# A change to a kernel

A Trainium2 kernel in raw Bass. Each change is traced through the code before it is run; then its result is given, and at the end why.

## The inputs

From the reference program:

~~~python
D_MODEL = 1024
BATCH = 1
SEQ = 512
DEPTH = 2
N_MEM = 256
XA_HEADS = 4
XA_HD = D_MODEL // XA_HEADS
W_A = D_MODEL
H_A = 8
HD_A = W_A // H_A
CONV_A = 4
C_RG = 8.0
W_B = D_MODEL // 2
POOL_WINDOWS = (2, 4, 8, 16)
G_B = len(POOL_WINDOWS)
HD_B = W_B // G_B
IN_AB = 2 * W_A + W_B
OUT_AB = W_A + W_B
CONV_C = 31
D_FF = 3 * D_MODEL
CONV_F = 3
EPS = 1e-6
N_EVEN = (DEPTH + 1) // 2
N_ODD = DEPTH // 2
DEPTH_2 = 1
GRID_W = 64
HEAD_DIM = 64
RWKV_HEADS = 8
RWKV_WIDTH = RWKV_HEADS * HEAD_DIM
DECAY_RANK = 64
ICLR_RANK = 64
GATE_RANK = 128
NA_HEADS = 8
NA_WIDTH = NA_HEADS * HEAD_DIM
NA_MAX_WIN_ROWS = 8
NA_WIN_COLS = 16
N_GROUPS = 4
EXPERTS_PER_GROUP = 8
N_EXPERTS = N_GROUPS * EXPERTS_PER_GROUP
D_EXPERT = 256
TOP_K_IN_GROUP = 2
RMS_EPS = 1e-6
GN_EPS = 64e-5
NEG_INF = -1e30
RWKV_COLS = 3 * RWKV_WIDTH + 2 * DECAY_RANK + 2 * ICLR_RANK + GATE_RANK
NA_COLS = 3 * NA_WIDTH
GATE_COLS = 2 * D_MODEL
IN_COLS = RWKV_COLS + NA_COLS + GATE_COLS
def setup_inputs(seed=0):
    out = dict(first_inputs(seed))
    for name, value in second_inputs(seed + 1).items():
        if name != "x":
            out[name + "_2"] = value
    return out
def setup_inputs(seed=0):
    import zlib
    import numpy as np
    out = dict(_drawn_inputs(seed))
    spreads = {}
    factors = {'a_gate_x_b': 4.694,
     'a_gate_a_b': 8.0,
     'c_b_pw1': 3.386,
     'c_ln_b': 3.149,
     'xa_norm': 4.07,
     'xa_mem_norm': 2.908,
     'lnx_g_2': 2.937,
     'lnx_b_2': 6.447,
     'q_gain_2': 8.0,
     'k_gain_2': 8.0,
     'rpb_2': 7.654,
     'b_gate_2': 8.0,
     'b_router_group_2': 46.943,
     'b_router_expert_2': 3.135}
    for name, (base, spread) in spreads.items():
        noise = np.random.default_rng([zlib.crc32(name.encode()), seed]).standard_normal(out[name].shape)
        drawn = base * np.exp(spread * noise) if base else spread * noise
        out[name] = __import__('jax').numpy.asarray(drawn.astype(out[name].dtype))
    for name, factor in factors.items():
        out[name] = (out[name] * factor).astype(out[name].dtype)
    return out
~~~

## The kernel

This version passes the check below. Parts that the changes do not touch are left out, as marked.

~~~python
import itertools
import math
from contextlib import ExitStack
import numpy as np
import concourse.bass as bass
from concourse import mybir
F32 = mybir.dt.float32
F32R = mybir.dt.float32r
U8 = mybir.dt.uint8
U32 = mybir.dt.uint32
ALU = mybir.AluOpType
ACT = mybir.ActivationFunctionType
AX_X = mybir.AxisListType.X
P = 128
D = 1024
S = 512
# ... lines 17 to 32 left out
N_EXPERTS = N_GROUPS * PER_GROUP
D_EXPERT = 256
CHUNK = 64
CAP = 64
SPARE = 2 * S // CAP
BLOCKS = N_EXPERTS + SPARE
PAIRS = BLOCKS // 2
WIDE, ROWS_AHEAD = 4, 3
LOADS_FIRST = 7
NO_ROW = 1 << 16
LEVELS = 6
QUARTER = 32
C_GROUPS = 5
def _vector_names():
    names = [("ab_norm", "ab_norm", 0), ("a_conv_b", "a_conv_b", 0), ("gx_b", "a_gate_x_b", 0),
             ("ga_b", "a_gate_a_b", 0), ("lam", "a_lambda", 0), ("bg_b", "b_group_b", 0),
             ("b_scale", "b_scale", 0), ("c_norm", "c_norm", 0), ("c_b1", "c_b_pw1", 0),
             ("c_dw_b", "c_dw_b", 0), ("c_ln_g", "c_ln_g", 0), ("c_ln_b", "c_ln_b", 0),
             ("c_b2", "c_b_pw2", 0)]
    for l in range(DEPTH):
# ... lines 53 to 64 left out
    at, n = {}, 0
    for key, _, _ in _vector_names():
        at[key] = n
# ... lines 68 to 70 left out
        at[key] = n
        n += taps * width // P
    for key in ("q_gain", "k_gain"):
        at[key] = n
# ... lines 75 to 103 left out
    first = np.clip(col - WIN_COLS // 2, 0, GRID_W - WIN_COLS)
    return (col[None, :] >= first[:, None]) & (col[None, :] < first[:, None] + WIN_COLS)
def _consts():
# ... lines 107 to 114 left out
    c["ones"] = np.ones((P, P))
# ... lines 116 to 126 left out
def _expert_consts():
    p = np.arange(P)
    c = {"before_less_one": (p[:, None] < p[None, :]) - 1.0, "one32": np.ones((P, 32)),
# ... lines 130 to 133 left out
         "pick": p[:, None] + P * np.arange(8)[None, :] - float(NO_ROW),
         "place": np.broadcast_to(np.arange(CAP), (P, CAP)), "block_id": np.broadcast_to(np.arange(BLOCKS), (P, BLOCKS)),
         "tile_seg": np.broadcast_to(np.arange(P) % 4 != 0, (P, P))}
# ... lines 137 to 155 left out
    at, n = {}, 0
    for k, v in arrays.items():
        at[k] = (n, v.shape[1])
        n += v.shape[1]
    return at, n
class Line:
    counting = True
    def __init__(self, sem, step=1):
        self.sem, self.step, self.count, self.value = sem, step, 0, {}
    def mark(self, *event):
        self.count += self.step
        assert self.value.get(event, self.count) == self.count, event
        self.value[event] = self.count
        return self.sem, self.step
    def at(self, *event):
        return self.sem, (self.value.get(event, self.step) if Line.counting else self.value[event])
    def now(self):
        return self.sem, self.count
class Counting:
    def matmul(self, *args, **kw):
        return self
# ... lines 177 to 179 left out
    def then_inc(self, *args):
        return self
    def wait_ge(self, *args):
        return self
def build(nc, stream, vectors, consts, rconsts, x_in, mem_in, gates_w, group_w, lora_w,
# ... lines 185 to 192 left out
    fill = itertools.count()
# ... lines 194 to 209 left out
    bank = [stack.enter_context(nc.psum_tensor(f"bank{i}", [P, S], F32)) for i in range(8)]
    def const(name):
        a, n = c_at[name]
        return cst[:, a:a + n]
# ... lines 214 to 288 left out
    STAGES = 6
# ... lines 290 to 414 left out
    pe_e, act_e, dve_e = line("pe_experts"), line("act_experts"), line("dve_experts")
    pool_e = line("pool_experts")
# ... lines 417 to 439 left out
        first = 0 if n < mixers_at else mixers_at
# ... lines 441 to 468 left out
    def matmul(T, out_ap, lhsT, rhs, first=True, last=True):
        return T.matmul(out_ap, lhsT, rhs, start=first, stop=last, skip_group_check=True)
# ... lines 471 to 474 left out
    def project(T, n, cols, c, acts, tiles, b, done, event, ready=None, width=S, rest=None):
# ... lines 476 to 486 left out
    def stt(V, out_ap, in0, scalar, in1, op0, op1):
        return V.scalar_tensor_tensor(out=out_ap, in0=in0, scalar=scalar, in1=in1, op0=op0, op1=op1)
    def ts(V, out_ap, a, s1, s2, op0, op1=None):
        return V.tensor_scalar(out_ap, a, s1, None, op0) if s2 is None else V.tensor_scalar(out_ap, a, s1, s2, op0, op1)
# ... lines 491 to 522 left out
    def dve_norm_tile(V, i, j, x_ready):
        V.wait_ge(*x_ready)
        if i == 6:
            V.wait_ge(*act_norm.at(7, "hi", j))
            stt(V, xg_of(7)[1][:, j, :], x[:, j, :], both_gains[:, j:j + 1], xg_of(7)[0][:, j, :].bitcast(F32),
                ALU.mult, ALU.subtract).then_inc(*dve_norm.mark(7, "lo", j))
        elif NORMS[i] is not None:
            V.wait_ge(*act_norm.at(i, "hi", j))
            stt(V, xg_of(i)[1][:, j, :], x[:, j, :], vcol(NORMS[i], j), xg_of(i)[0][:, j, :].bitcast(F32),
                ALU.mult, ALU.subtract).then_inc(*dve_norm.mark(i, "lo", j))
    def pool_norm_sums(G, i, beside=None):
# ... lines 534 to 554 left out
    def pe_norm_sums(T, i):
# ... lines 556 to 558 left out
        matmul(T, bank[7][:, :], const("ones"), square_sum_of(i), True, False)
        T.wait_ge(*act_norm.at(i, "square", KT - 1))
        matmul(T, bank[7][:, :], const("ones"), square[:, (KT - 1) % 2, :], False, True).then_inc(
            *pe_norm.mark(i, "sum"))
    def act_norm_root(A, i):
        A.wait_ge(*pe_norm.at(i, "sum"))
        A.activation(root[:, :], bank[7][:, :], ACT.Sqrt, scale=1.0 / D, bias=const("eps")).then_inc(
# ... lines 566 to 571 left out
    def pe_out(T, units, cols, acts, tiles, done, tag, i=None, ready=None, opened=None, after=None):
# ... lines 573 to 597 left out
    def dve_out(V, units, cols, done, added, tag, i=None, bias=None, beside=None, after=None, taken=0):
        for u, n in enumerate(units):
# ... lines 600 to 603 left out
            for c in range(cols // P):
# ... lines 605 to 608 left out
                else:
                    stt(V, x[:, j, :], held(*tag, j)[:, :], vcol(bias, j), x[:, j, :], ALU.add, ALU.add).then_inc(
# ... lines 611 to 615 left out
        if i is not None and i not in (6, 8):
            dve_norm_rstd(V, i)
    def units_of(name, n, first=0):
# ... lines 619 to 816 left out
    def dve_decay(V):
        V.wait_ge(*vec_load.at("vectors"))
        ts(V, decay_n, vec[:, col["lam"]:col["lam"] + KT], -1.0, None, ALU.mult).then_inc(*dve_ab.mark("n"))
# ... lines 820 to 822 left out
        ts(V, decay_s, decay_e, 2.0, None, ALU.add).then_inc(*dve_ab.mark("d0"))
# ... lines 824 to 830 left out
        ts(V, decay_e, decay_q, 1.0 / 17, 1.0 / 15, ALU.mult, ALU.add).then_inc(*dve_ab.mark("d4"))
        for k in (13, 11, 9, 7, 5, 3, 1):
# ... lines 833 to 835 left out
            ts(V, decay_e, decay_e, 1.0 / k, None, ALU.add).then_inc(*dve_ab.mark("series_add", k))
        V.wait_ge(*dve_ab.now())
        V.tensor_tensor(decay_e, decay_e, decay_s, ALU.mult).then_inc(*dve_ab.mark("d5"))
        ts(V, decay_n, decay_n, 0.0, None, ALU.max).then_inc(*dve_ab.mark("d6"))
        V.wait_ge(*dve_ab.now())
        stt(V, decay_e, decay_e, 2.0, decay_n, ALU.mult, ALU.add).then_inc(*dve_ab.mark("d7"))
        V.wait_ge(*dve_ab.now())
        ts(V, decay_pos, decay_e, 8.0, None, ALU.mult).then_inc(*dve_ab.mark("decay_pos"))
        ts(V, decay_neg, decay_e, -8.0, None, ALU.mult).then_inc(*dve_ab.mark("decay_neg"))
    def dve_mixer(V):
        def head(h):
# ... lines 847 to 852 left out
            for k in range(CONV_A - 1):
# ... lines 854 to 856 left out
                stt(V, ab_xr[:, i, s:], ab_zr[:, i, 0:S - s], ab_tap(h)(k), ab_xr[:, i, s:], ALU.mult,
# ... lines 858 to 871 left out
        def pool(g):
            u = src = pool_u[g]
            for st in range(g + 1):
                dst = pool_scratch[g][(g - st) % 2]
                sh = 1 << st
                V.wait_ge(*dve_ab.now())
                V.tensor_tensor(dst[:, sh:], src[:, sh:], src[:, 0:S - sh], ALU.add).then_inc(
                    *dve_ab.mark("sum", g, st))
                V.tensor_copy(dst[:, 0:sh], src[:, 0:sh]).then_inc(*dve_ab.mark("head", g, st))
                src = dst
            V.wait_ge(*dve_ab.now())
            V.tensor_tensor(ab_tmp[2][:, 0:16], src[:, 0:16], const(f"pool{g}"), ALU.mult).then_inc(
                *dve_ab.mark("first", g))
            V.wait_ge(*dve_ab.now())
            stt(V, src, src, 1.0 / POOL_WINDOWS[g], u, ALU.mult, ALU.subtract).then_inc(*dve_ab.mark("mean", g))
# ... lines 887 to 889 left out
        def grouped(*gs):
            for g in gs:
                V.wait_ge(*pe_ab.at("group", g))
                ts(V, ab_tmp[g % 2][:, :], held("group", g)[:, :], vcol("bg_b", g), vcol("b_scale", g), ALU.add,
# ... lines 894 to 898 left out
        def multipliers(mine):
            for h in mine:
# ... lines 901 to 905 left out
                stt(V, ab_mult[h], ab_tmp[2][:, :], 1.0, ab_mult[h], ALU.add, ALU.mult).then_inc(
# ... lines 907 to 1031 left out
    def dve_memory(V, u):
        m = xa[0]
        for k in (2 * u, 2 * u + 1):
            V.wait_ge(*act_xa.at(0, "m_hi", k))
            stt(V, m["m_lo"][:, k, :], xa_mem[:, k % 2, :], vcol("xa_mem_norm0", k),
# ... lines 1037 to 1063 left out
    def pe_xa_begin(T):
        b = take_bank(T, ("mem_sum",), act_xa, "m_root")
        T.wait_ge(*pool_xa.at("mem_sum", KT - 1))
        matmul(T, b[:, 0:N_MEM], const("ones"), xa[0]["sum"][:, :]).then_inc(*pe_xa.mark("mem_sum"))
        pe_keys(T, 0, 0, 1)
    def act_xa_begin(A):
        act_take(A, place[("wk0", 0)])
        A.wait_ge(*pe_xa.at("mem_sum"))
        A.activation(xa_m_rstd[:, :], held("mem_sum")[:, 0:N_MEM], ACT.Sqrt, scale=1.0 / D,
                     bias=const("eps")).then_inc(*act_xa.mark("m_root"))
# ... lines 1074 to 1087 left out
    def pe_xa_stage(T, l):
        m, i = xa[l], xa_norm_before(l)
        if l == 0:
            b = take_bank(T, ("m_col",), dve_xa, "m_col")
            T.wait_ge(*dve_xa.at("m_rstd"))
            for t in range(2):
                mm = matmul(T, b[:, t:t + 1], xa_m_rstd[0:1, t * P:(t + 1) * P], const("ident")[0:1, 0:1])
# ... lines 1095 to 1126 left out
        for h in range(XA_HEADS):
# ... lines 1128 to 1143 left out
            for pair in range(2):
                T.wait_ge(*dve_xa.at(l, "p", h, pair, 1))
                for u in range(2):
                    for t in range(2):
                        qt = 2 * pair + u
                        mm = T.transpose(b_t[t][:, qt * P:(qt + 1) * P], m["p"][:, pair, u, t * P:(t + 1) * P],
                                         const("ident"))
# ... lines 1151 to 1194 left out
    def dve_xa_stage(V, l):
# ... lines 1196 to 1212 left out
        for h in range(XA_HEADS):
            dve_take(V, place[(f"wv{l}", h)])
            for pair in range(2):
# ... lines 1216 to 1220 left out
                ts(V, st[:, 2:4], st[:, 0:2], -XA_HD ** -0.5, None, ALU.mult).then_inc(*dve_xa.mark(l, "top", h, pair))
            for pair in range(2):
# ... lines 1223 to 1226 left out
                for u in range(2):
                    ts(V, m["p"][:, pair, u, :], m["p"][:, pair, u, :], st[:, 6 + u:7 + u], None,
                       ALU.mult).then_inc(*dve_xa.mark(l, "p", h, pair, u))
            for t in range(2):
# ... lines 1231 to 1233 left out
                ts(V, m["v"][:, h % 2, t, :], held(l, "v", h, t)[:, 0:2 * P], xa_m_col[:, t:t + 1], None,
# ... lines 1235 to 1291 left out
    def dve_ffn(V, l):
# ... lines 1293 to 1297 left out
        for p in range(3):
            for j in range(KT):
# ... lines 1300 to 1305 left out
                for k in range(CONV_F - 1):
# ... lines 1307 to 1309 left out
                    stt(V, m["g"][:, s, sh:], m["z"][:, s, 0:S - sh], f_tap(l, ch)(k), m["g"][:, s, sh:], ALU.mult,
# ... lines 1311 to 1343 left out
    def pe_conformer(T):
# ... lines 1345 to 1350 left out
        def mean(j):
            T.wait_ge(*dve_c.at("h", j))
            matmul(T, bank[7][:, :], const("ones"), c_h[:, j, :], j == 0, j == KT - 1).then_inc(*pe_c.mark("mean", j))
# ... lines 1354 to 1375 left out
        for j in range(KT):
            T.wait_ge(*act_c.at("square", j))
            matmul(T, b[:, :], const("ones"), square[:, j % 2, :], j == 0, j == KT - 1).then_inc(*pe_c.mark("var", j))
# ... lines 1379 to 1381 left out
    def act_conformer(A):
# ... lines 1383 to 1409 left out
        A.activation(c_mu[:, :], held("c_var")[:, :], ACT.Sqrt, scale=1.0 / D, bias=const("eps")).then_inc(
# ... lines 1411 to 1418 left out
    def dve_conformer(V):
# ... lines 1420 to 1439 left out
        def pointwise(j):
            i = j % 2
            dve_take(V, place[("pw1", j)])
            if j == 0:
                for k in range(KT):
                    V.wait_ge(*act_xa.at(1, "m_hi", k))
                    stt(V, xa[1]["m_lo"][:, k, :], c_mem[:, k, :], vcol("xa_mem_norm1", k),
# ... lines 1447 to 1456 left out
        for j in range(KT):
# ... lines 1458 to 1461 left out
            stt(V, c_t1[:, i, :], c_t1[:, i, :], vcol("c_b1", j), c_t2[:, i, :], ALU.add, ALU.mult).then_inc(
                *dve_c.mark("glu", j))
            V.wait_ge(*act_c.at("last_tap", j))
            for k in range(CONV_C - 1 - 4 * C_GROUPS):
                s = CONV_C - 1 - k
                V.wait_ge(*dve_c.now())
                stt(V, c_h[:, j, s:], c_t1[:, i, 0:S - s], c_tap(j)(k), c_h[:, j, s:], ALU.mult, ALU.add).then_inc(
# ... lines 1469 to 1488 left out
        for j in range(KT + 1):
            if j < KT:
                stt(V, c_h[:, j, :], c_h[:, j, :], vcol("c_ln_g", j), c_inv[:, :], ALU.mult, ALU.mult).then_inc(
# ... lines 1492 to 1499 left out
    def pe_final(T):
        b = take_bank(T, ("gained",), dve_final, "sum")
        T.wait_ge(*pool_norm.at(7, "sum", KT - 2))
        matmul(T, b[:, :], const("ones"), gained_sum, True, False)
        T.wait_ge(*act_norm.at(7, "square", KT - 1))
        matmul(T, b[:, :], const("ones"), gained[(KT - 1) % 2], False, True).then_inc(*pe_norm.mark(7, "sum"))
    def act_final(A):
        A.wait_ge(*act_norm.at(6, "root"))
        A.activation(square[:, 0, :], root[:, :], ACT.Square, scale=float(np.sqrt(D * EPS))).then_inc(
# ... lines 1509 to 1511 left out
    def dve_final_norm(V):
# ... lines 1513 to 1518 left out
        for j in range(KT):
# ... lines 1520 to 1522 left out
            stt(V, x[:, j, :], x[:, j, :], vcol("final", j), root[:, :], ALU.mult, ALU.mult).then_inc(
# ... lines 1524 to 1565 left out
    def pe_second(T, first):
# ... lines 1567 to 1572 left out
        for t in range(4):
            mm = matmul(T, b[:, t:t + 1], rstd[0:1, t * P:(t + 1) * P], const("ident")[0:1, 0:1])
# ... lines 1575 to 1587 left out
        def qk_sum(t, c):
            b = take_bank(T, ("qk_sum", t, c), act_p, "qk_root", t, c)
            T.wait_ge(*act_p.at("qk_square", t, c))
            matmul(T, b[:, :], const("head_ones"), square[:, c, :]).then_inc(*pe_p.mark("qk_sum", t, c))
# ... lines 1592 to 1607 left out
    def act_second(A, first):
# ... lines 1609 to 1623 left out
        def qk_root(t, c):
# ... lines 1625 to 1627 left out
            A.activation(root[:, :], held("qk_sum", t, c)[:, :], ACT.Sqrt, scale=1.0 / HEAD,
                         bias=const("eps")).then_inc(*act_p.mark("qk_root", t, c))
# ... lines 1630 to 1650 left out
    def dve_second(V, first):
# ... lines 1652 to 1655 left out
        ts(V, p_mu0[:, :], p_mu0[:, :], -1.0, 1.0, ALU.mult, ALU.add).then_inc(*dve_p.mark("mu0"))
        ts(V, p_gain8[:, :], vcol("q_gain"), HEAD ** -0.5, None, ALU.mult).then_inc(*dve_p.mark("gain8"))
        V.wait_ge(*x_spilled[0].at("x"))
        for s, (name, u, c, mu) in enumerate(p_shifts):
            dst, z = shift_target(s), p_shift[:, s % 2, :]
# ... lines 1661 to 1667 left out
            stt(V, dst[:, 1:], z[:, 0:S - 1], vcol("mu_prev", mu), dst[:, 1:], ALU.mult, ALU.add).then_inc(
                *dve_p.mark("previous", s))
            V.wait_ge(*dve_p.now())
            stt(V, dst[:, 0:S - 1], z[:, 1:], vcol("mu_next", mu), dst[:, 0:S - 1], ALU.mult, ALU.add).then_inc(
# ... lines 1672 to 1675 left out
        for u in range(2):
            dve_take(V, place[("na_v", u)])
            for t in range(4):
# ... lines 1679 to 1681 left out
                ts(V, p_stage[:, i % STAGES, 0:2 * P], held("nav", u, t)[:, 0:2 * P], p_rcol[:, t:t + 1], None,
                   ALU.mult).then_inc(*dve_p.mark("out", i))
        def qk_out(t, c):
            i = P_QK + 2 * t + c
            dst = p_stage[:, i % STAGES, :]
# ... lines 1687 to 1689 left out
            stt(V, dst, dst, p_gain8[:, :] if c == 0 else vcol("k_gain"), square[:, c, :], ALU.mult,
# ... lines 1691 to 1701 left out
        for m in range(2 * KT):
# ... lines 1703 to 1711 left out
            if m == FIRST_AT:
# ... lines 1713 to 1715 left out
                ts(V, rw_omka[:, :], vec[:, col["k_a"]:col["k_a"] + 4], -1.0, 1.0, ALU.mult, ALU.add).then_inc(
# ... lines 1717 to 1767 left out
    def repeated(ap, n):
        return ap.unsqueeze(1).to_broadcast([P, n, HEAD])
    def blocks(b, n):
# ... lines 1771 to 1885 left out
        first = quarter(0)
# ... lines 1887 to 1906 left out
    def pe_parts(T):
# ... lines 1908 to 1913 left out
        def head_sums(T, b, squares):
            for i in range(4):
                mm = matmul(T, b[:, 2 * i:2 * i + 2], squares[:, i * P:(i + 1) * P], const("head_ones")[:, 0:P:HEAD])
            return mm
        def spread(T, b, columns):
            for i in range(4):
                for e in range(2):
                    mm = matmul(T, b[half_rows(e), i * P:(i + 1) * P],
                                columns[:, 2 * i + e:2 * i + e + 1].to_broadcast([P, HEAD]), const("ident"))
            return mm
        def key(t):
# ... lines 1925 to 1931 left out
            for i in range(4):
                mm = T.transpose(b[:, i * P:(i + 1) * P], rkv_of(t)[2][:, i * P:(i + 1) * P], const("ident"))
# ... lines 1934 to 1940 left out
        def direction(t, d):
# ... lines 1942 to 1954 left out
            for i in range(4):
                mm = T.transpose(b[:, i * P:(i + 1) * P], A_[:, i * P:(i + 1) * P], const("ident"))
# ... lines 1957 to 1997 left out
            for l in range(1, LEVELS):
# ... lines 1999 to 2008 left out
                if l == 3 or l == 4:
# ... lines 2010 to 2012 left out
                    for i in range(4):
                        mm = T.transpose(b[:, i * P:(i + 1) * P], src[:, i * P:(i + 1) * P], const("ident"))
# ... lines 2015 to 2091 left out
        def tail(t):
# ... lines 2093 to 2097 left out
            matmul(T, b[:, :], const("head_ones"), rw_tail[:, 0, :]).then_inc(*pe_tail.mark("sum", t))
            b = take_bank(T, ("tail_bonus", t), dve_tail, "bonus", t)
            T.wait_ge(*dve_tail.at("rk", t))
            matmul(T, b[:, :], const("head_ones"), rw_ksum[:, t % 2, :]).then_inc(*pe_tail.mark("bonus", t))
# ... lines 2102 to 2119 left out
        def attention():
            for u in range(8):
# ... lines 2122 to 2134 left out
                for k in range(4):
                    b = take_bank(T, ("na_t", u, k), act_na, "pT", u, k)
                    for i in na_order:
                        if k == 0:
                            T.wait_ge(*dve_na.at("p", u, i))
                        mm = T.transpose(b[:, i * P:(i + 1) * P], na_score[:, i, k * P:(k + 1) * P], const("ident"))
# ... lines 2141 to 2160 left out
    def act_parts(A):
# ... lines 2162 to 2169 left out
        def key(t):
# ... lines 2171 to 2174 left out
            A.activation(kk_root, held("kk", t)[:, 0:8], ACT.Sqrt, scale=1.0, bias=const("kk_eps")).then_inc(
# ... lines 2176 to 2181 left out
        def direction(t, d):
# ... lines 2183 to 2233 left out
            for l in range(1, LEVELS):
                A.wait_ge(*by_pe.at("U", t, l))
                A.activation(one["U"][:, :, :], blocks(held("U", t, d, l), 8), ACT.Copy).then_inc(*done.mark("U", t, l))
# ... lines 2237 to 2267 left out
        def tail(t):
# ... lines 2269 to 2279 left out
            A.activation(tail_root, held("tail_var", t)[:, 0:8], ACT.Sqrt, scale=1.0 / HEAD,
                         bias=const("gn_eps")).then_inc(*act_tail.mark("root", t))
# ... lines 2282 to 2323 left out
    def dve_parts(V):
        def quarter(t):
            return [key(t)] + [direction(t, d) for d in range(2)]
        def key(t):
            V.wait_ge(*rkv_load[t % 3][1].at(t))
            ts(V, rw_kk[:, :], rkv_of(t)[1], vcol("k_k", t), None, ALU.mult).then_inc(*dve_kk.mark("k", t))
# ... lines 2330 to 2337 left out
        def direction(t, d):
# ... lines 2339 to 2350 left out
            ts(V, t0, t0, -float(np.exp(-0.5)), None, ALU.mult).then_inc(*done.mark("lw", t))
# ... lines 2352 to 2358 left out
            ts(V, Kh, t1, vcol("k_a", t), rw_omka[:, t:t + 1], ALU.mult, ALU.add).then_inc(*done.mark("kd0", t))
# ... lines 2360 to 2362 left out
            V.tensor_tensor(t3, t2, t0, ALU.subtract).then_inc(*done.mark("before", t))
# ... lines 2364 to 2366 left out
            total = by_chunk(t2)[:, :, CHUNK - 1:CHUNK].to_broadcast([P, 8, CHUNK])
# ... lines 2368 to 2379 left out
            stt(V, A_, A_, -1.0, kk, ALU.mult, ALU.mult).then_inc(*done.mark("A", t))
# ... lines 2381 to 2390 left out
            for q in range(2):
                V.wait_ge(*by_pe.at("AB", t, q))
                V.copy_predicated(one["X"][:, fours(q), :], repeated(rw_masks[:, low, :], 4),
                                  blocks(held("AB", t, d, q), 4)).then_inc(*done.mark("X0", t, q))
# ... lines 2395 to 2411 left out
            for l in range(1, LEVELS):
                yield
                if l < LEVELS - 1:
                    V.wait_ge(*by_pe.at("X", t, l))
                    V.copy_predicated(one["X"][:, :, :], repeated(rw_masks[:, 2 * l + low, :], 8),
                                      blocks(held("X", t, d, l), 8)).then_inc(*done.mark("X", t, l))
                V.wait_ge(*by_pe.at("XT", t, l))
                V.copy_predicated(XT[:, :, :], repeated(rw_masks[:, 2 * l + up, :], 8),
                                  blocks(held("XT", t, d, l), 8)).then_inc(*done.mark("XT", t, l))
# ... lines 2421 to 2426 left out
            for e in range(2):
                V.tensor_tensor(even_odd(MT[:, :, :])[:, e], even_odd(MT[:, :, :])[:, e],
                                part_of(held("MZ", t, d, e), 0), ALU.add).then_inc(*done.mark("MT", t, e))
                V.tensor_copy(even_odd(N_[:, :, :])[:, e], blocks(held("N", t, d, e), 4)).then_inc(*done.mark("N", t, e))
# ... lines 2431 to 2446 left out
                V.tensor_tensor(St[:, c_next, :], held("S", t, d, step)[:, 0:HEAD], N_[:, c, :], ALU.add).then_inc(
                    *done.mark("S", t, step))
# ... lines 2449 to 2451 left out
        def tail(t):
# ... lines 2453 to 2455 left out
            stt(V, ksum, ksum, vcol("r_k", t), r_, ALU.mult, ALU.mult).then_inc(*dve_tail.mark("rk", t))
# ... lines 2457 to 2462 left out
            stt(V, yt, held("tail_sum", t)[:, :], -1.0 / HEAD, yt, ALU.mult, ALU.add).then_inc(
# ... lines 2464 to 2467 left out
            ts(V, ksum, ksum, vcol("lnx_b", t), None, ALU.add).then_inc(*dve_tail.mark("shifted", t))
# ... lines 2469 to 2478 left out
            stt(V, yt, yt, vcol("lnx_g", t), ksum, ALU.mult, ALU.add).then_inc(*dve_tail.mark("scaled", t))
# ... lines 2480 to 2484 left out
        def attention():
            for u in range(8):
                yield
                for i in na_order:
# ... lines 2489 to 2499 left out
                    ts(V, st[:, 0:1], st[:, 3:4], -1.0, None, ALU.mult).then_inc(*dve_na.mark("top", u, i))
                    if i // 2:
                        yield
                for i in na_order:
# ... lines 2504 to 2507 left out
                    ts(V, na_score[:, i, :], na_score[:, i, :], st[:, 2:3], None, ALU.mult).then_inc(
# ... lines 2509 to 2513 left out
    def pool_parts(G):
        def quarter(t):
            return [direction(t, d) for d in range(2)]
        def pool_decays(t, d):
# ... lines 2518 to 2521 left out
            G.tensor_tensor(one["MT2"][:, t % 2], rconst("ident2").unsqueeze(1).to_broadcast([P, 8, HEAD]),
                            one["DC"][:, :].unsqueeze(2).to_broadcast([P, 8, HEAD]), ALU.mult).then_inc(
# ... lines 2524 to 2572 left out
    def pe_combine(T, mixing_na):
# ... lines 2574 to 2585 left out
        matmul(T, bank[7][:, :], const("ones"), square_sum_of(8), True, False)
# ... lines 2587 to 2589 left out
        for k in range(KT):
            if k == 2:
                T.wait_ge(*act_norm.at(8, "square", KT - 1))
                matmul(T, bank[7][:, :], const("ones"), square[:, (KT - 1) % 2, :], False, True).then_inc(
                    *pe_norm.mark(8, "sum"))
            if k == 5:
                b_col = take_bank(T, ("e_col",), dve_e, "col")
                T.wait_ge(*act_norm.at(8, "root"))
                for t in range(4):
                    mm = matmul(T, b_col[:, t:t + 1], root[0:1, t * P:(t + 1) * P], const("ident")[0:1, 0:1])
                mm.then_inc(*pe_e.mark("col"))
# ... lines 2601 to 2603 left out
        mm.then_inc(*pe_e.mark("router"))
        unit_end[router_unit] = (pe_e, ("router",))
    def act_combine(A):
        first, second = new_splits(place[("o_na", 1)])
# ... lines 2608 to 2627 left out
        first, second = new_splits(place[("o_na", 1)])
# ... lines 2629 to 2671 left out
    r_e8, r_e_tmp = piece(4, 8), piece(4, 8)
    r_v1, r_v2, r_one1, r_one2 = piece(4, 1), piece(4, 1), piece(4, 8), piece(4, 8)
    r_w1, r_w2 = piece(4, 1), piece(4, 1)
    r_choices, r_both = piece(2, 4 * 32), piece(32, 4)
    r_choice = [r_choices[:, c, :].rearrange("p (t e) -> p t e", t=4) for c in range(2)]
    r_rank, r_quot, r_beyond = piece(4, 32), piece(4, 32), piece(4, 32)
    r_so_far = piece(32, 4)
# ... lines 2679 to 2681 left out
    r_of_block = e_spread[:, 512:512 + 8 * BLOCKS].rearrange("p (i b) -> p i b", i=8)
    r_at_place = e_place[:, :, :].rearrange("p a b -> p (a b)")[:, 0:8 * CAP].rearrange("p (i r) -> p i r", i=8)
    r_count, r_blocks, r_ended, r_begun = piece(32), piece(32), piece(32), piece(32)
# ... lines 2685 to 2687 left out
    def flat(ap):
        return ap.rearrange("p a b -> p (a b)")
    def econst(name):
        a, n = ec_at[name]
        return e_c[:, a:a + n]
# ... lines 2693 to 2699 left out
        first = 4 + 6 * (k - 1) if k else 0
        return first + 2 * half, first + 2 * half + 1
    def down_at(k):
        first = 4 + 6 * k + (4 if k + 1 < PAIRS else 0)
# ... lines 2704 to 2706 left out
    def unit_read(m):
        k = e_order.index(e_units[m][0] // 2)
        return pe_e.at("down", k, 1) if e_units[m][1] == 2 else pe_e.at("gate", k, e_units[m][1])
# ... lines 2710 to 2719 left out
    def sp_experts(Y):
# ... lines 2721 to 2730 left out
        for m in range(LOADS_FIRST, RAWS):
            if m == WIDE + RAW + 2 * (SLOTS - 1):
                Y.wait_ge(*pe_e.at("router"))
# ... lines 2734 to 2752 left out
    def pe_rows_of_tile(T, j):
        T.wait_ge(*act_e.at("h", j))
        b = take_bank(T, ("rows", j), act_e, "row", j, 3)
        for t in range(4):
            mm = T.transpose(b[:, t * P:(t + 1) * P], h_tile(j)[:, t * P:(t + 1) * P], const("ident"))
        mm.then_inc(*pe_e.mark("rows", j))
    side_rows = [slice(CAP * s, CAP * (s + 1)) for s in range(2)]
    def pe_turn_rows(T, k):
        T.wait_ge(*row_load[k % ROWS_AHEAD].at(k))
        for half in range(2):
            b = take_bank(T, ("turn", k, half), (act_e, dve_e)[half], "h_turned", k, half)
            for c in range(4):
                kt = 4 * half + c
                mm = T.transpose(b[:, c * P:(c + 1) * P], e_h_row[:, k % ROWS_AHEAD, kt * P:(kt + 1) * P],
                                 const("ident"))
            mm.then_inc(*pe_e.mark("turn", k, half))
    def pe_gate_up(T, k):
        b = take_bank(T, ("e_gate", k), dve_e, "he", k)
        for half in range(2):
# ... lines 2772 to 2780 left out
            mm.then_inc(*pe_e.mark("gate", k, half))
    def pe_turn_he(T, k):
        b = take_bank(T, ("turn_he", k), act_e, "he_turned", k)
        T.wait_ge(*dve_e.at("he", k))
        for c in range(2):
            mm = T.transpose(b[:, c * P:(c + 1) * P], e_he[:, k % 2, c * P:(c + 1) * P], const("ident"))
        mm.then_inc(*pe_e.mark("turn_he", k))
    def pe_down(T, k):
# ... lines 2789 to 2792 left out
        for half in range(2):
# ... lines 2794 to 2799 left out
            mm.then_inc(*pe_e.mark("down", k, half))
    def pe_experts(T):
        for j in range(2):
            pe_rows_of_tile(T, j)
        b = take_bank(T, ("logits",), dve_e, "logits")
        T.wait_ge(*dve_e.at("z"))
        for t in range(4):
            mm = T.transpose(b[:, t * 36:(t + 1) * 36], square[0:36, 0, t * P:(t + 1) * P], const("ident")[0:36, 0:36])
        mm.then_inc(*pe_e.mark("logits"))
# ... lines 2809 to 2823 stand in the diff
                            r_of_block[:, i, :].rearrange("p (k s) -> p s k", s=2)[:, s, :], i == 0, i == 7)
        mm.then_inc(*pe_e.mark("table"))
        pe_turn_rows(T, 0)
        for k in range(PAIRS + 1):
            if k < PAIRS:
                pe_gate_up(T, k)
            if k + 1 < PAIRS:
# ... lines 2831 to 2835 left out
        for t in range(4):
            for half in range(2):
                b = take_bank(T, ("x_row", t, half), dve_e, "out_w1", t, half)
                for c in range(4):
                    mm = T.transpose(b[:, c * P:(c + 1) * P], x[:, 4 * half + c, t * P:(t + 1) * P], const("ident"))
                mm.then_inc(*pe_e.mark("x_row", t, half))
    def act_h_tile(A, j):
        if j >= 4:
            A.wait_ge(*pe_e.at("rows", j - 2))
        elif j == 3:
            A.wait_ge(*pe_e.at("logits"))
        A.activation(h_tile(j), x[:, j, :], ACT.Identity, scale=vcol("norm2_g", j)).then_inc(*act_e.mark("h", j))
    def act_rows_of_tile(A, j):
        A.wait_ge(*pe_e.at("rows", j))
# ... lines 2850 to 2853 left out
    def act_turn_rows(A, k):
        A.wait_ge(*pe_e.at("turn", k, 0))
        if k >= 2:
            A.wait_ge(*pe_e.at("gate", k - 2, 0))
        A.activation(e_h_turned[:, k % 2, 0:4, :], held("turn", k, 0)[:, :].rearrange("p (k c) -> p k c", k=4),
                     ACT.Copy).then_inc(*act_e.mark("h_turned", k, 0))
    def act_experts(A):
# ... lines 2861 to 2871 left out
        for k in range(PAIRS + 1):
            if k < PAIRS:
                A.wait_ge(*pe_e.at("gate", k, 1))
                if k >= 2:
                    A.wait_ge(*pe_e.at("turn_he", k - 2))
# ... lines 2877 to 2880 left out
            if k >= 1:
                A.wait_ge(*pe_e.at("down", k - 1, 0))
# ... lines 2883 to 2886 left out
            if k < PAIRS:
                A.wait_ge(*pe_e.at("turn_he", k))
# ... lines 2889 to 2891 left out
    def per_tile(ap, n):
        return ap.to_broadcast([P, 4, n])
    def over_tiles(ap):
        return ap.unsqueeze(1).to_broadcast([P, 4, 32])
    def dve_first_of(V, name, dst, values, top, n, seg, tmp_ap):
        V.wait_ge(*dve_e.now())
        V.tensor_tensor(dst, values, per_tile(top, n), ALU.is_equal).then_inc(*dve_e.mark(name, "equal"))
        V.wait_ge(*dve_e.now())
# ... lines 2900 to 2908 stand in the diff
        V.wait_ge(*pe_e.at("router"))
        V.tensor_copy(square[0:36, 0, :], held("router")[0:36, :]).then_inc(*dve_e.mark("z"))
        V.wait_ge(*e_const_load.at("bias"))
        V.wait_ge(*pe_e.at("logits"))
        V.tensor_tensor(r_logits, held("logits")[:, 0:4 * 36].rearrange("p (t c) -> p t c", t=4),
                        e_rcol[:, :].unsqueeze(2).to_broadcast([P, 4, 36]), ALU.mult).then_inc(*dve_e.mark("scaled"))
        V.wait_ge(*dve_e.now())
        V.tensor_tensor(r_logits, r_logits, e_rb[:, :].unsqueeze(1).to_broadcast([P, 4, 36]), ALU.add).then_inc(
            *dve_e.mark("logits"))
        gl, el = r_logits[:, :, 0:4], r_logits[:, :, 4:36]
        of_group = r_g_one.unsqueeze(3).to_broadcast([P, 4, 4, 8])
# ... lines 2920 to 2925 left out
        V.tensor_tensor(by_group, el.rearrange("p t (g e) -> p t g e", g=4), of_group, ALU.mult).then_inc(
            *dve_e.mark("e_of_group"))
        V.wait_ge(*dve_e.now())
        V.tensor_reduce(r_e8, by_group.rearrange("p t g e -> p t e g"), AX_X, ALU.add).then_inc(*dve_e.mark("e8"))
        V.wait_ge(*dve_e.now())
        V.tensor_reduce(r_v1, r_e8, AX_X, ALU.max).then_inc(*dve_e.mark("v1"))
        dve_first_of(V, "one1", r_one1, r_e8, r_v1, 8, "seg8", r_e_tmp)
        V.wait_ge(*dve_e.now())
        stt(V, r_e8, r_one1, -3e38, r_e8, ALU.mult, ALU.add).then_inc(*dve_e.mark("e8_rest"))
        V.wait_ge(*dve_e.now())
# ... lines 2936 to 2951 stand in the diff
        ts(V, r_w1, r_w2, 1.0, None, ALU.add).then_inc(*dve_e.mark("w_sum"))
        V.wait_ge(*dve_e.at("g_sum"))
        V.reciprocal(r_p_group, r_p_group).then_inc(*dve_e.mark("p_group"))
        V.wait_ge(*dve_e.at("w_sum"))
        V.reciprocal(r_w1, r_w1).then_inc(*dve_e.mark("w_inv"))
        V.wait_ge(*dve_e.now())
        V.tensor_tensor(r_w1, r_w1, r_p_group, ALU.mult).then_inc(*dve_e.mark("w1"))
        V.wait_ge(*dve_e.now())
        V.tensor_tensor(r_w2, r_w2, r_w1, ALU.mult).then_inc(*dve_e.mark("w2"))
    def dve_place_rows(V):
        count = held("ranks")[:, P:P + 32]
# ... lines 2963 to 2968 stand in the diff
            stt(V, r_quot, rank, float(m * CAP), r_beyond if m == 2 else r_quot, ALU.is_ge, ALU.add).then_inc(
                *dve_e.mark(f"quot{m}"))
            V.wait_ge(*dve_e.at("blocks", m - 1))
            stt(V, r_blocks, count, float(m * CAP + 1), r_blocks, ALU.is_ge, ALU.add).then_inc(
                *dve_e.mark("blocks", m))
        V.wait_ge(*dve_e.at(f"quot{S // CAP - 1}"))
        stt(V, r_rank, r_quot, -float(CAP), rank, ALU.mult, ALU.add).then_inc(*dve_e.mark("rank_in_block"))
        V.wait_ge(*dve_e.at("blocks", S // CAP - 1))
        V.tensor_tensor_scan(r_ended, econst("one32"), r_blocks, 0.0, ALU.mult, ALU.add).then_inc(*dve_e.mark("ended"))
        V.wait_ge(*dve_e.at("rank_in_block"))
        V.tensor_tensor(r_over[0].rearrange("p (c n) -> p c n", c=2), r_choices,
                        flat(r_rank).unsqueeze(1).to_broadcast([P, 2, P]), ALU.mult).then_inc(
            *dve_e.mark("rank_if_chosen"))
        V.wait_ge(*dve_e.at("ended"))
        V.tensor_tensor(r_begun, r_ended, r_blocks, ALU.subtract).then_inc(*dve_e.mark("begun"))
        V.wait_ge(*dve_e.at("rank_if_chosen"))
        V.tensor_reduce(r_rank_of, r_over[0].rearrange("p (i e) -> p i e", i=8), AX_X, ALU.add).then_inc(
            *dve_e.mark("rank_of"))
        V.wait_ge(*dve_e.at("begun"))
        V.tensor_tensor(r_begun, r_begun, econst("above"), ALU.add).then_inc(*dve_e.mark("spare_at"))
        V.wait_ge(*dve_e.at("rank_of"))
        V.tensor_tensor(r_at_place, r_rank_of.unsqueeze(2).to_broadcast([P, 8, CAP]),
                        econst("place").unsqueeze(1).to_broadcast([P, 8, CAP]), ALU.is_equal).then_inc(
            *dve_e.mark("at_place"))
        V.wait_ge(*dve_e.at("spare_at"))
        V.tensor_tensor(r_quot, r_quot, over_tiles(r_begun), ALU.add).then_inc(*dve_e.mark("spare_block"))
        V.wait_ge(*dve_e.now())
        V.tensor_tensor(r_quot, r_quot, r_beyond, ALU.mult).then_inc(*dve_e.mark("if_beyond"))
        V.wait_ge(*dve_e.now())
        V.tensor_tensor(r_quot, r_quot, over_tiles(econst("expert")), ALU.add).then_inc(*dve_e.mark("block_at"))
        V.wait_ge(*dve_e.now())
        V.tensor_tensor(r_over[1].rearrange("p (c n) -> p c n", c=2), r_choices,
                        flat(r_quot).unsqueeze(1).to_broadcast([P, 2, P]), ALU.mult).then_inc(
            *dve_e.mark("block_if_chosen"))
        V.wait_ge(*dve_e.now())
        V.tensor_reduce(r_block_of, r_over[1].rearrange("p (i e) -> p i e", i=8), AX_X, ALU.add).then_inc(
            *dve_e.mark("block_of"))
# ... lines 3006 to 3015 stand in the diff
        V.wait_ge(*dve_e.now())
        V.tensor_reduce(r_owner, owners, AX_X, ALU.add).then_inc(*dve_e.mark("owner"))
        V.wait_ge(*dve_e.now())
        ts(V, r_owner, r_owner, 3.0 * P, None, ALU.mult).then_inc(*dve_e.mark("owner_row"))
        V.wait_ge(*dve_e.now())
        for u in range(3):
            V.tensor_tensor(e_w_index[:, :, u], r_owner, econst("row")[:, u:u + 1].to_broadcast([P, SPARE]),
                            ALU.add).then_inc(*dve_e.mark("w_index", u))
        V.wait_ge(*pe_e.at("table"))
        ts(V, r_picked, held("table")[:, 0:PAIRS], float(NO_ROW), None, ALU.add).then_inc(*dve_e.mark("picked"))
        V.wait_ge(*dve_e.now())
        ts(V, r_second, r_picked, float(S), -float(S), ALU.is_ge, ALU.mult).then_inc(*dve_e.mark("second"))
# ... lines 3028 to 3030 left out
    def dve_turn_rows(V, k):
        V.wait_ge(*pe_e.at("turn", k, 1))
        if k >= 2:
            V.wait_ge(*pe_e.at("gate", k - 2, 1))
        V.tensor_copy(e_h_turned[:, k % 2, 4:8, :], held("turn", k, 1)[:, :].rearrange("p (k c) -> p k c", k=4)).then_inc(
            *dve_e.mark("h_turned", k, 1))
    def dve_experts(V):
# ... lines 3038 to 3042 left out
        for k in range(PAIRS + 1):
# ... lines 3044 to 3049 left out
            if k >= 1:
                V.wait_ge(*pe_e.at("down", k - 1, 1))
# ... lines 3052 to 3055 left out
        for t in range(4):
            for half in range(2):
                cols = slice(half * S, (half + 1) * S)
                V.wait_ge(*pe_e.at("x_row", t, half))
# ... lines 3060 to 3062 left out
                stt(V, e_out[t][:, cols], e_raws[t][:, cols], r_w1[:, t, :], held("x_row", t, half)[:, :],
                    ALU.mult, ALU.add).then_inc(*dve_e.mark("out_w1", t, half))
                V.wait_ge(*dve_e.now())
                stt(V, e_out[t][:, cols], e_raws[t][:, D + half * S:D + (half + 1) * S], r_w2[:, t, :],
                    e_out[t][:, cols], ALU.mult, ALU.add).then_inc(*dve_e.mark("out", t, half))
    def pool_gather(G, dst, src, index, limit=None):
        at_rows = bass.IndirectOffsetOnAxis(ap=index, axis=0)
        if limit is None:
            return G.indirect_dma_start(dst, None, src, at_rows)
        return G.indirect_dma_start(dst, None, src, at_rows, bounds_check=limit, oob_is_err=False)
    def pool_load_rows(G, k):
        if k >= ROWS_AHEAD:
            G.wait_ge(*pe_e.at("turn", k - ROWS_AHEAD, 1))
# ... lines 3076 to 3084 left out
        e, u = e_units[n]
        pool_gather(G, e_raws[n % RAWS], expert_rows, e_w_index[:, e - N_EXPERTS, u:u + 1],
                    3 * P * N_EXPERTS - 1).then_inc(*e_spare_load[n % RAWS].mark(n))
    def pool_use(G, ms):
        for m in ms:
            n = m + RAWS
            if n < len(e_units) and e_units[n][0] >= N_EXPERTS:
# ... lines 3092 to 3097 stand in the diff
            pool_load_rows(G, k)
        G.memset(e_spread[:, 512 + 8 * BLOCKS:D], 0.0).then_inc(*pool_e.mark("cleared"))
        G.wait_ge(*pool_e.at("cleared"))
        pool_load_rows(G, ROWS_AHEAD - 1)
        G.wait_ge(*pe_e.at("router"))
        for m in range(RAWS):
            if e_units[m][0] >= N_EXPERTS:
# ... lines 3105 to 3125 left out
        first = quarter(0)
# ... lines 3127 to 3141 left out
        first = quarter(0)
# ... lines 3143 to 3157 left out
        first = quarter(0)
# ... lines 3159 to 3171 left out
        first = quarter(0)
# ... lines 3173 to 3190 left out
    def programs(T, A, V, G, Y):
        for one in lines:
            one.count = 0
# ... lines 3194 to 3302 left out
~~~

## The check

Each version is built for the chip and then run in the instruction-level simulator with its race detector on. The run must end, and the outputs must be finite and agree with the reference within bounds. A version can fail by a data race, a semaphore race, a deadlock, NaN or inf, wrong values, a read of memory that it has not written, or a refusal by the build. The simulator fills memory that was never written with NaN and refuses most reads of bytes that still belong to an earlier tile. The race detector takes semaphore waits and drains, with what follows from them, as order. Queue order serves between TensorE's matmuls and transposes, except in the row-tile case below; on another engine it does not order a compute instruction's write after an earlier compute instruction's read, whatever the distance. It also counts as data races, when nothing orders them, two engines on one PSUM bank and 32-partition quadrant, reads included; two matmuls from different row tiles of one tiling mode into one bank and quadrant; and two Pool instructions in which different Q7 cores both read or both write the same 16 partitions, the cores being counted from each operand's start partition. A wait on an engine's compute instruction covers its earlier compute instructions. Most reads of SBUF or PSUM bytes last written under another tensor's name are refused, padding included.

## Change 1, to the kernel above

~~~diff
--- before.py
+++ after.py
@@ -2809,15 +2809,17 @@
         for j in range(2, 6):
             pe_rows_of_tile(T, j)
         b = take_bank(T, ("ranks",), dve_e, "rank_in_block")
-        T.wait_ge(*dve_e.at("so_far"))
+        T.wait_ge(*dve_e.at("both"))
         T.wait_ge(*e_const_load.at("bias"))
         matmul(T, b[:, 0:P], econst("before_less_one"), flat(r_both), True, False)
-        matmul(T, b[:, 0:P], const("ones"), flat(r_so_far), False, True)
-        matmul(T, b[:, P:P + 32], const("ones"), r_so_far[:, :, 3]).then_inc(*pe_e.mark("ranks"))
+        T.wait_ge(*dve_e.at("so_far"))
+        matmul(T, b[:, 0:P], const("ones"), flat(r_so_far), False, True).then_inc(*pe_e.mark("ranks"))
+        matmul(T, b[:, P:P + 32], const("ones"), r_so_far[:, :, 3]).then_inc(*pe_e.mark("counts"))
         for j in range(6, KT):
             pe_rows_of_tile(T, j)
         b = take_bank(T, ("table",), dve_e, "table")
         T.wait_ge(*dve_e.at("of_block"))
+        T.wait_ge(*pool_e.at("at_place"))
         for i in range(8):
             for s, rows in enumerate(side_rows):
                 mm = matmul(T, b[rows, 0:PAIRS], r_at_place[:, i, :],
@@ -2900,9 +2902,7 @@
         V.tensor_tensor_scan(flat(tmp_ap), const(seg), flat(dst), 0.0, ALU.mult, ALU.add).then_inc(
             *dve_e.mark(name, "so_far"))
         V.wait_ge(*dve_e.now())
-        ts(V, tmp_ap, tmp_ap, 1.0, None, ALU.is_equal).then_inc(*dve_e.mark(name, "is_one"))
-        V.wait_ge(*dve_e.now())
-        V.tensor_tensor(dst, dst, tmp_ap, ALU.mult).then_inc(*dve_e.mark(name, "first"))
+        stt(V, dst, tmp_ap, 1.0, dst, ALU.is_equal, ALU.mult).then_inc(*dve_e.mark(name, "first"))
     def dve_choose(V):
         V.wait_ge(*pe_e.at("col"))
         V.reciprocal(e_rcol[:, :], held("e_col")[:, 0:4]).then_inc(*dve_e.mark("col"))
@@ -2936,16 +2936,18 @@
         V.tensor_reduce(r_v2, r_e8, AX_X, ALU.max).then_inc(*dve_e.mark("v2"))
         dve_first_of(V, "one2", r_one2, r_e8, r_v2, 8, "seg8", r_e_tmp)
         V.wait_ge(*dve_e.now())
+        V.tensor_tensor(r_e_tmp, r_one1, r_one2, ALU.add).then_inc(*dve_e.mark("one_or_other"))
+        V.wait_ge(*dve_e.now())
+        V.tensor_tensor(r_both.rearrange("p (g e) t -> p t g e", g=4),
+                        r_e_tmp.unsqueeze(2).to_broadcast([P, 4, 4, 8]), of_group, ALU.mult).then_inc(*dve_e.mark("both"))
+        V.wait_ge(*dve_e.now())
+        V.tensor_tensor_scan(flat(r_so_far), econst("tile_seg"), flat(r_both), 0.0, ALU.mult, ALU.add).then_inc(
+            *dve_e.mark("so_far"))
         V.tensor_tensor(r_w2, r_v2, r_v1, ALU.subtract).then_inc(*dve_e.mark("v_less"))
         for c, one in enumerate((r_one1, r_one2)):
             V.tensor_tensor(r_choice[c].rearrange("p t (g e) -> p t g e", g=4),
                             one.unsqueeze(2).to_broadcast([P, 4, 4, 8]), of_group, ALU.mult).then_inc(
                 *dve_e.mark("choice", c))
-        V.wait_ge(*dve_e.now())
-        V.tensor_tensor(r_both.rearrange("p e t -> p t e"), r_choice[0], r_choice[1], ALU.add).then_inc(*dve_e.mark("both"))
-        V.wait_ge(*dve_e.now())
-        V.tensor_tensor_scan(flat(r_so_far), econst("tile_seg"), flat(r_both), 0.0, ALU.mult, ALU.add).then_inc(
-            *dve_e.mark("so_far"))
     def dve_weights(V):
         V.wait_ge(*act_e.at("w2_exp"))
         V.tensor_reduce(r_p_group, r_g_tmp, AX_X, ALU.add).then_inc(*dve_e.mark("g_sum"))
@@ -2963,6 +2965,7 @@
         rank = held("ranks")[:, 0:P].rearrange("p (e t) -> p t e", t=4)
         V.wait_ge(*pe_e.at("ranks"))
         ts(V, r_beyond, rank, float(CAP), None, ALU.is_ge).then_inc(*dve_e.mark("beyond"))
+        V.wait_ge(*pe_e.at("counts"))
         ts(V, r_blocks, count, float(CAP + 1), None, ALU.is_ge).then_inc(*dve_e.mark("blocks", 1))
         for m in range(2, S // CAP):
             V.wait_ge(*dve_e.at("beyond" if m == 2 else f"quot{m - 1}"))
@@ -3006,10 +3009,7 @@
         V.wait_ge(*dve_e.now())
         V.tensor_tensor(r_of_block, r_block_of.unsqueeze(2).to_broadcast([P, 8, BLOCKS]),
                         econst("block_id").unsqueeze(1).to_broadcast([P, 8, BLOCKS]), ALU.is_equal).then_inc(
-            *dve_e.mark("is_block"))
-        V.wait_ge(*dve_e.now())
-        V.tensor_tensor(r_of_block, r_of_block, econst("pick").unsqueeze(2).to_broadcast([P, 8, BLOCKS]),
-                        ALU.mult).then_inc(*dve_e.mark("of_block"))
+            *dve_e.mark("of_block"))
         owners = e_spread[:, 0:SPARE * 32].rearrange("p (b e) -> p b e", b=SPARE)
         V.tensor_tensor(owners, econst("block").unsqueeze(2).to_broadcast([P, SPARE, 32]),
                         r_ended.unsqueeze(1).to_broadcast([P, SPARE, 32]), ALU.is_ge).then_inc(*dve_e.mark("owners"))
@@ -3092,6 +3092,9 @@
                 G.wait_ge(*unit_read(m))
                 pool_load_spare(G, n)
     def pool_experts(G):
+        G.wait_ge(*dve_e.at("at_place"))
+        G.tensor_tensor(r_at_place, r_at_place, econst("pick").unsqueeze(2).to_broadcast([P, 8, CAP]),
+                        ALU.mult).then_inc(*pool_e.mark("at_place"))
         G.wait_ge(*h_store.at(3))
         G.wait_ge(*dve_e.at("table"))
         for k in range(ROWS_AHEAD - 1):
~~~

### Trace

**Step 1. Hunks in order.**
- H1 (`pe_experts`, ranks): the wait on "so_far" becomes a wait on "both" before the first matmul and on "so_far" before the second. The mark "ranks" moves to the second matmul. The third matmul (`b[:, P:P + 32]`, same bank) gets a new mark "counts". Semaphore `pe_e`, bank `held("ranks")`.
- H1 (table): a new wait on `pool_e.at("at_place")` before the table matmuls.
- H2 (`dve_first_of`): `ts` plus `tensor_tensor` are fused into one `stt`. The mark "is_one" and one wait go.
- H3 (`dve_choose`): `r_both` is now built from `r_e_tmp = r_one1 + r_one2` times `of_group`. The scan follows. "v_less" and the two "choice" writes move after "so_far".
- H4 (`dve_place_rows`): a wait on "counts" is added before the read of `count`.
- H5: the multiply of `r_of_block` by "pick" goes. "of_block" now marks the `is_equal`.
- H6 (`pool_experts`): a new GpSimd in-place multiply of `r_at_place` by "pick", marked `pool_e` "at_place".

**Step 2. The ranks bank, writers and readers.**
`b = take_bank(T, ("ranks",), dve_e, "rank_in_block")` is one of `bank[i]`, shape `[P, S]` F32. That is 512 × 4 B = 2 KiB per partition, one full bank.
- M1: `b[:, 0:P]`, start. Columns 0..127, bytes 0..511.
- M2: `b[:, 0:P]`, stop, increments `pe_e` to a value n ("ranks").
- M3: `b[:, P:P + 32]`, columns 128..159, bytes 512..639, increments to n+1 ("counts").

Each stationary operand (`before_less_one`, `ones`) is 128 × 128, so each output covers partitions 0..127, all four quadrants.

The VectorE side reads:
`V.wait_ge(*pe_e.at("ranks"))`
`ts(V, r_beyond, rank, float(CAP), None, ALU.is_ge)` with `rank = held("ranks")[:, 0:P]...`
`V.wait_ge(*pe_e.at("counts"))`

Before the change, "ranks" sat on M3, so this wait covered all three writes. After it, the wait is met at n, when M2 completes.

**Step 3. Is the "beyond" read ordered against M3?**
The question is whether anything puts M3 before the read, or the read before M3.
- M3 before the read: a wait on M2 covers TensorE's earlier instructions only, and M3 is later. The wait for n+1 stands after the `ts` for "beyond", so it protects the `r_blocks` line and what follows it, not the read by "beyond". Within `dve_place_rows`, the two lines ahead of the "ranks" wait only form the views `count` and `rank`.
- An earlier VectorE wait that implies M3: the printed waits in `dve_choose` are on `pe_e` "col", "router" and "logits", all before M1. `dve_weights` waits on `act_e.at("w2_exp")`. The ScalarE lines around that mark and the call order in `dve_experts` (3038 to 3042) are left out; no printed line ties them to M3.
- The read before M3: M3 follows M2 with no wait between them. TensorE's next printed wait on `dve_e` past "so_far" is "of_block", after M3.

The bytes are disjoint (0..511 against 512..639), but the bank and the quadrants are shared. The Trainium skill, "PSUM — Partial Sum Buffer", states that a TensorE write and a VectorE read on one bank × quadrant collide even at disjoint columns, and that guarding must go by bank and quadrant, not by address. The check counts this pair as a data race. On the printed lines M3's write and the "beyond" read are unordered, on every schedule.

**Step 4. M1 under the earlier wait.**
M1 reads `flat(r_both)` after `dve_e.at("both")`, the mark on the instruction that writes all of `r_both` (4 × 4 × 8 = 128 elements = `piece(32, 4)`). The scan then reads `r_both` too, in SBUF, read against read. M2 and M3 read `r_so_far` after `T.wait_ge(*dve_e.at("so_far"))`. M3's start clears the bank's written-bits after M2 has finished the group, in queue order, and the data stays. Nothing is wrong here.

**Step 5. H2, the fused instruction.**
`stt` computes `(tmp_ap is_equal 1.0) mult dst`, the same value as the two old lines. The `V.wait_ge(*dve_e.now())` before it covers the scan that writes `tmp_ap` and reads `dst`. All operands are SBUF with shape `[P, 4, n]`. `tmp_ap` is no longer overwritten with the 0/1 mask. For `r_e_tmp` the next use is a write. The group call with `r_g_tmp` lies in lines 2920 to 2925, left out. The value holds.

**Step 6. H3, the new `r_both`.**
"one_or_other" overwrites `r_e_tmp` after a `now()` wait, which covers the "first" instruction that read it. The old value was `one1·g + one2·g`; the new one is `(one1 + one2)·g`, identical for 0/1 masks. The view `"p (g e) t -> p t g e"` gives `[P, 4, 4, 8]`, with expert index 8g+e as in `r_choice`. A four-dimensional output with the same two broadcast inputs; only the strides differ (steps 1, 32, 4). The scan waits on `now()`.

Is `r_choices` still ordered before its reader? It was covered by the `now()` before "both". Now the reader "rank_if_chosen" waits on `dve_e.at("rank_in_block")`, a later mark on the same semaphore than both "choice" marks, which covers them. "v_less" reads `r_v1`, `r_v2`, both covered by earlier `now()` waits, and its mark is found by name. The ScalarE reader of `r_w2` is left out.

**Step 7. H5 and H6, moving "pick".**
The table is the sum over i and p of `at_place[p, i, r] · of_block[p, i, b]`. The factor `pick[p, i]` moves from one side to the other, and the product is unchanged: for p = 5, i = 2 it is 5 + 256 − 65536 = −65275, exact in fp32. `r_at_place` is 8 × 64 = 512 elements, and "pick" broadcasts to `[P, 8, CAP]`.

GpSimd waits on `dve_e.at("at_place")`, the writer of `r_at_place`. That mark follows VectorE's `e_const_load.at("bias")` wait, the one TensorE also uses before `econst`. `e_c` is the constants tile; the declaration of `e_place` is left out, and TensorE reads it as a stationary operand, so it is SBUF and legal for GpSimd. TensorE waits on `pool_e` "at_place" and on "of_block". The removed `now()` wait guarded only the removed multiply; `owners` writes `e_spread[:, 0:512]` (16 × 32), disjoint from `r_of_block` at 512..895 (8 × 48).

Can it deadlock? "at_place" on VectorE depends on "ranks" and "counts", neither of which waits on GpSimd in the printed lines. GpSimd's later `dve_e.at("table")` wait comes after its increment. `pool_e` counts 1 for "at_place" and 2 for "cleared", looked up by name. No cycle shows.

**Step 8. Weighing.**
Steps 4 to 7 close, apart from lines left out. Step 3 does not: M3's write to columns 128..159 and VectorE's read of columns 0..127 share a bank and all quadrants with no ordering wait, since the "counts" wait stands one instruction too late. The detector goes by order, not timing, so this holds on every schedule, and it comes before the table stage. The remaining doubt is an unseen transitive wait or a builder refusal of the new operands. The forecast is a data race by PSUM bank conflict.

Verdict before the run: it fails with a data race (chance of passing: 6 in 100).

### Result

The version failed with a data race.

~~~text
PsumBankConflict: PSUM bank conflict (core 0): DVE READ(bank6) and the earlier PE WRITE(bank6) both use PSUM bank 6, partitions 0-31, and nothing orders them: the earlier instruction is PE instruction #12068 and engine DVE is only synchronized with PE instructions through #12067.
Prior Instruction I-14040 :  PE Matmult out=[dt.float32@bank6_set+128:[[512, 128], [1, 32]]] in=[dt.float32@e_routing_set+1099:[[1472, 128], [4, 32]], dt.float32@const_sb_set+323:[[499, 128], [1, 128]]] start_tensor_calc=True stop_tensor_calc=True tile_size=(128, 128) tile_position=(0, 0)  update:S[pe_experts]++1
Current Instruction I-21893 : DVE TensorScalarPtr wait:S[pe_experts]>=10 out=[dt.float32@e_routing_set+968:[[1472, 128], [1, 128]]] in=[dt.float32@bank6_set:[[512, 128], [1, 4], [4, 32]], 64] op0=AluOpType.is_ge reverse0=False op1=AluOpType.bypass reverse1=False apply_transpose=False is_tensor_scalar_addr=False is_scalar_tensor_tensor=False is_tensor_tensor_scan=False negate_second_output=False  update:S[dve_experts]++1
~~~

## Trying a fix

Step 3 found this fault. PE #12068, the write at bank6_set+128, is the "counts" matmul; the DVE read's wait, `pe_experts` >= 10, reaches only #12067, "ranks". The repair must put the "counts" wait before "beyond"; both matmuls keep their split waits and bank.

~~~diff
--- before.py
+++ after.py
@@ -2964,7 +2964,6 @@
         count = held("ranks")[:, P:P + 32]
         rank = held("ranks")[:, 0:P].rearrange("p (e t) -> p t e", t=4)
-        V.wait_ge(*pe_e.at("ranks"))
+        V.wait_ge(*pe_e.at("counts"))
         ts(V, r_beyond, rank, float(CAP), None, ALU.is_ge).then_inc(*dve_e.mark("beyond"))
-        V.wait_ge(*pe_e.at("counts"))
         ts(V, r_blocks, count, float(CAP + 1), None, ALU.is_ge).then_inc(*dve_e.mark("blocks", 1))
         for m in range(2, S // CAP):
~~~

The wait on "counts" covers the third matmul and, with it, both earlier ones, so every VectorE read of the ranks bank follows all three writes. No count changes and no cycle arises, since TensorE needs only "both" and "so_far" before "counts". The remaining risk is a second fault in the GpSimd multiply by "pick", in the views of `r_both`, or in left-out users of the tiles; the printed lines show none. Chance of passing: 88 in 100.

The patched version passed the check.

The run confirms that with the "counts" wait first the race is gone and no second fault shows; it was not run on a chip. The patch cures the fault. "beyond" gives up its start beside the third matmul; a bank of its own for that matmul could keep it, so the forecast's "must" is too strong. The forecast's "TensorE needs only "both" and "so_far" before "counts"" is false: `T.wait_ge(*e_const_load.at("bias"))` and `take_bank` stand there too.

## Why change 1 failed

The deciding rule is that two engines on one bank and quadrant must be ordered, even at disjoint columns. The check states it, and the Trainium skill, "PSUM — Partial Sum Buffer", agrees. In the kernel before the change the same read was protected because "ranks" sat on the third matmul, and a wait on an engine's compute instruction covers its earlier compute instructions.

A chip is exposed too. By that page an overlap raises `PSUM_COLLISION` (status 1004) and the reader mostly gets wrong data. Whether these two instructions overlap in time on a chip is not run.

The trace in hindsight. The forecast was right, and step 3 decided it; the n of step 2 is 10 in the message.

Step 3 rested on the left-out call order in `dve_experts` and ScalarE lines; the message shows that no transitive wait covers the third matmul. Step 5 (`r_g_tmp`), step 6 (the reader of `r_w2`) and step 7 (`e_place`, and `pool_e` counting 1 and 2) also rested on left-out lines. The build accepted the new operands. The patched version keeps the fused `stt`, the new `r_both` and the GpSimd multiply, and its pass settles those doubts for the simulator only. The trace named no second fault, and none showed.

To carry over. When a completion mark moves to an earlier matmul so that a reader can start sooner, list the later matmuls into the same PSUM bank and quadrant, and check that each access of the reader is ordered against each of them, either because the reader waits for that matmul or because that matmul waits for the reader, even where the columns are disjoint.
